# A change to a kernel

A Trainium2 kernel in raw Bass. Each change is traced through the code before it is run; then its result is given, and at the end why.

## The inputs

From the reference program:

~~~python
D_MODEL = 1024
BATCH = 1
SEQ = 1024
DEPTH = 1
D_MIX = D_MODEL
D_CONV = D_MIX // 2
CONV_GROUPS = 8
D_GLA = D_MIX - D_CONV
GLA_HEADS = 4
HEAD_V = D_GLA // GLA_HEADS
HEAD_K = HEAD_V // 2
D_GLA_K = GLA_HEADS * HEAD_K
GATE_RANK = 16
GATE_NORMALIZER = 16.0
CHUNK = 64
D_FF = 2816
CONV_WIDTH = 3
EPS = 1e-6
SPLIT_SIZES = (D_CONV, D_CONV, D_CONV,
               D_GLA_K, D_GLA_K, D_GLA, D_GLA,
               GATE_RANK, GATE_RANK)
D_IN = sum(SPLIT_SIZES)
N_MIXERS = 2
RMS_EPS = 1e-6
MLA_HEADS = 8
QK_NOPE_DIM = 128
QK_ROPE_DIM = 64
V_HEAD_DIM = 128
Q_LORA_RANK = 384
KV_LORA_RANK = 256
ROPE_THETA = 10000.0
Q_BLOCK = 128
MLA_WIDTH = MLA_HEADS * V_HEAD_DIM
MLA_QK_DIM = QK_NOPE_DIM + QK_ROPE_DIM
MLA_IN_WIDTH = Q_LORA_RANK + KV_LORA_RANK + QK_ROPE_DIM + MLA_WIDTH
HYENA_WIDTH = D_MODEL
HYENA_ORDER = 2
SHORT_CONV = 3
POS_EMB_DIM = 33
POS_BANDS = (POS_EMB_DIM - 1) // 2
FILTER_HIDDEN = 64
N_DIRS = 2
DECAY_TARGET = 1e-2
FAST_DECAY_PCT = 0.3
def setup_inputs(seed=0):
    out = dict(first_inputs(seed))
    for name, value in second_inputs(seed + 1).items():
        if name != "x":
            out[name + "_2"] = value
    return out
def setup_inputs(seed=0):
    import zlib
    import numpy as np
    out = dict(_drawn_inputs(seed))
    spreads = {}
    factors = {'gate_bias_fwd': 4.613,
     'gate_bias_bwd': 4.299,
     'l0_norm_2': 8.0,
     'l0_q_norm_2': 8.0,
     'l0_kv_norm_2': 8.0,
     'final_norm_2': 5.9}
    for name, (base, spread) in spreads.items():
        noise = np.random.default_rng([zlib.crc32(name.encode()), seed]).standard_normal(out[name].shape)
        drawn = base * np.exp(spread * noise) if base else spread * noise
        out[name] = jnp.asarray(drawn.astype(out[name].dtype))
    for name, factor in factors.items():
        out[name] = (out[name] * factor).astype(out[name].dtype)
    return out
~~~

## The kernel

This version passes the check below. Parts that the changes do not touch are left out, as marked.

~~~python
from contextlib import ExitStack
import concourse.bass as bass
from concourse import mybir
ACT = mybir.ActivationFunctionType
ALU = mybir.AluOpType
AX = mybir.AxisListType
F32 = mybir.dt.float32
F32R = mybir.dt.float32r
U8 = mybir.dt.uint8
P = 128
T = 1024
HT = 512
D = 1024
KT = D // P
TT = T // P
# ... lines 16 to 20 left out
DMA = 16
EPS = 1e-6
MH = 8
ROPE = 64
# ... lines 25 to 29 left out
STG = 2
U_CONV = 13
U_OUT = 25
U_FF = U_OUT + 16
SP = 5
NS = FT - SP
U_SW = U_FF + 2 * SP
U_DOWN = U_SW + 7 * NS
DK = FT // 2
DOWNS = 7 * DK
U_L0 = U_DOWN + DOWNS
# ... lines 41 to 44 left out
BY_ACT = (1, 2, 3, *range(U_OUT + 2, U_L0 + 4), *range(U_L0 + 5, U_L0 + 14))
# ... lines 46 to 53 left out
SW_TAKEN = [(q + back, part) for q in range(SP, FT + 1) for back, part in ((-1, "C22"), (-1, "C12"), (0, "C11"))
            if SP <= q + back < FT]
SW_TAKEN[0:2] = [(SP, "C22"), (SP, "C11")]
# ... lines 57 to 63 stand in the diff
E_CONV = U_CONV
E_OUT = U_OUT
E_L0 = E_OUT + 2 * KT
# ... lines 67 to 76 left out
def block_kernel(nc, xT, w_units, cols, w_gate, cos_t, sin_t, ident_t, mask_t, outT):
    ctx = ExitStack()
    with ctx:
# ... lines 80 to 83 left out
        def over(*tensors):
            with ExitStack() as s:
                return [s.enter_context(nc.sbuf_tensor(*t)) for t in tensors]
        mix = nc.dram_tensor("mix", (12 * P, T), F32, kind="Internal").ap()
        resid1 = nc.dram_tensor("resid1", (KT, P, T), F32, kind="Internal").ap()
        resid2 = nc.dram_tensor("resid2", (KT, P, T), F32, kind="Internal").ap()
# ... lines 90 to 104 left out
        rstd = sb("rstd", [P, T])
# ... lines 106 to 111 left out
        yo, = over(("yo", [P, KT, T], F32))
# ... lines 113 to 122 left out
        pth, ptl, vh, vl, pp = over(
            ("pth", [P, TT, HT], F32R), ("ptl", [P, TT, HT], F32R), ("vh", [P, TT, 2 * P], F32R),
            ("vl", [P, TT, 2 * P], F32R), ("pp", [P, 4, T], F32))
        y3, res = over(("y3", [P, KT, T], F32), ("res", [P, KT, T], F32))
        sb("region2", [P, 16 * T])
        yah, yal, cum, m01, lr, wg = over(
            ("yah", [P, 4, T], F32R), ("yal", [P, 4, T], F32R), ("cum", [P, HEADS, T], F32),
            ("m01", [P, T], F32), ("lr", [P, T], F32), ("wg", [P, HEADS, P], F32))
        spill, _y, sgo, _z, spv, scf, scb = over(
            ("spill", [P, 3, T], F32), ("pad3", [P, 4, T], F32), ("sgo", [P, T], F32), ("pad4", [P, HEADS, T], F32),
            ("spv", [P, NCH, P], F32), ("scf", [P, HT], F32), ("scb", [P, HT], F32))
        _i, rks, rkw = over(("pad15", [P, 4, T], F32), ("rks", [P, KT, 32], F32), ("rkw", [P, KT, 32], F32))
        _w, xr = over(("pad5", [P, 12, T], F32), ("xr", [P, 2, T], F32))
        uu, t3h, t3l, t4l, t1h, t1l, cc = over(
            ("uu", [P, 2, T], F32), ("t3h", [P, 4, HT], F32R), ("t3l", [P, 4, HT], F32R), ("t4l", [P, 4, HT], F32R),
# ... lines 138 to 146 stand in the diff
        _a, _b, knh, knl, rope, qpb = over(
            ("pad6", [P, 4, T], F32), ("pad7", [P, CT, T], F32), ("knh", [P, 2, T], F32R),
# ... lines 149 to 155 left out
        def bank(n):
            return psum[:, n, :]
        def slot(n):
            return psum[:, 2 * n:2 * n + 2, :].rearrange("p a b -> p (a b)")
        def in_slot(n):
            return wh[:, n], wl[:, n]
        EXTRA = ((wx[:, 0], wx[:, 1]), (wx[:, 2], wx[:, 3]))
# ... lines 163 to 167 left out
        SW_PLACES = {"P1": half_slot(2 * SP - 1, 0), "P2": half_slot(2 * SP - 1, 1),
                     "P6": half_slot(2 * SP, 0), "P5": half_slot(2 * SP, 1),
                     "P7": half_slot(2 * SP + 1, 0), "P4": half_slot(2 * SP + 1, 1), "P3": (sw3[:, 0:4], sw3[:, 4:8])}
        T0, T1 = slice(0, HT), slice(HT, T)
# ... lines 172 to 205 left out
        def product_unit(q, kind):
            return U_SW + SW_UNITS.index((q, kind))
        def product_done(q, kind):
            return U_SW + SW_ORDER.index((q, kind)) + 1
        def taken_after(q, part):
            return 2 * SP + SW_TAKEN.index((q, part)) + 1
        def snapped_after(q, n):
            return 3 * (q - SP) + n + 1
        def snap_place(q, n):
            return (root[:, T0], (root[:, T1], rstd[:, T0])[(q - SP) % 2], rstd[:, T1])[n]
        def made(name, piece):
            return 2 * SW_MADE.index(name) + piece + 1
# ... lines 218 to 223 stand in the diff
        def pair_stage(q, s):
            return wstage[:, (U_SW + s) % STG]
        def pair_staged(q, s):
            n = U_SW + 2 * (q - SP) + s
            return w_loaded[n % STG], DMA * (n // STG + 1)
# ... lines 229 to 232 left out
        def ring(u):
            return (u - U_L0 + 1) % RING
        def place(u):
            if u < U_OUT:
                return in_slot(u % RING)
            if u < U_FF + 5:
                return OUT_PLACES[u - U_OUT]
            if u < U_SW:
                return in_slot((u - U_FF + 2) % RING)
            if u < U_DOWN:
                return SW_PLACES[SW_UNITS[u - U_SW][1]]
# ... lines 244 to 250 stand in the diff
                return None
            if U_OUT + 3 <= u < U_OUT + 7:
                return U_OUT
            if u == U_OUT + 7:
                return U_OUT + 1
            if u in (U_OUT + 8, U_OUT + 9):
                return u - 6
            if u in (U_OUT + 10, U_OUT + 11):
                return U_OUT + 1
            if U_OUT + 12 <= u < U_FF + 5:
                return u - DEEP + 1
            if U_FF + 5 <= u < U_FF + 8:
                return u - 3
            if U_SW <= u < U_DOWN:
# ... lines 265 to 268 left out
            if U_DOWN <= u < U_DOWN + 4:
                return product_done(FT - 1, ("P1", "P6", "P5", "P2")[u - U_DOWN])
# ... lines 271 to 277 stand in the diff
        def dram_unit(u):
            return u if u < U_OUT + KT else u - KT if u < U_SW else u - KT - 5 * NS - (DOWNS - FT)
        def down_unit(p):
            return w_units[U_DOWN - KT - 5 * NS + p]
        def left_dram(s):
# ... lines 283 to 288 stand in the diff
            if k < CT:
                return ch[:, PART[k], :], cl[:, PART[k], :]
# ... lines 291 to 293 left out
        def last_out(m, half):
            return bank(7) if m == half == 0 else slot(m % 3)[:, half * HT:half * HT + HT]
# ... lines 296 to 316 left out
        w_loaded = [sem(f"w_loaded{i}") for i in range(STG)]
        w_high, w_split, w_act = sem("w_high"), sem("w_split"), sem("w_act")
        unit_done = sem("unit_done")
        col_in, const_in, tile_in = sem("col_in"), sem("const_in"), [sem(f"tile_in{k}") for k in range(KT)]
        ones_set, m01_set, pad_set = sem("ones_set"), sem("m01_set"), sem("pad_set")
        mask_set = sem("mask_set")
        h_hi, h_lo, sq_ready, sq_used = sem("h_hi"), sem("h_lo"), sem("sq_ready"), sem("sq_used")
        root_ready, rstd_ready, evac = sem("root_ready"), sem("rstd_ready"), sem("evac")
# ... lines 325 to 339 left out
        half_tile, norm_sum = sem("half_tile"), sem("norm_sum")
        xr_in = [[sem(f"xr_in{k}{half}") for half in range(2)] for k in range(2)]
        res_scaled, res_ready, res_out = sem("res_scaled"), sem("res_ready"), sem("res_out")
        sw_sum, sw_hi, sw_lo, sw_snap = sem("sw_sum"), sem("sw_hi"), sem("sw_lo"), sem("sw_snap")
        w_sum, val_taken, halves_done = sem("w_sum"), sem("val_taken"), sem("halves_done")
        up_evac, tap_sum, act_silu, a_mul = sem("up_evac"), sem("tap_sum"), sem("act_silu"), sem("a_mul")
# ... lines 346 to 351 stand in the diff
        y_even, y_odd = sem("y_even"), sem("y_odd")
        rope_in, rope_part, kp_sum, kp_hi, kp_lo = sem("rope_in"), sem("rope_part"), sem("kp_sum"), sem("kp_hi"), sem("kp_lo")
# ... lines 354 to 359 left out
        s_inv, p_ready, t_done, pt_hi, pt_lo = sem("s_inv"), sem("p_ready"), sem("t_done"), sem("pt_hi"), sem("pt_lo")
# ... lines 361 to 363 left out
        half_done, y_scaled = sem("half_done"), sem("y_scaled")
# ... lines 365 to 370 left out
        def wait(eng, s, v):
            if not isinstance(v, int) or v > 0:
                eng.wait_ge(s, v)
        PIECES = (
# ... lines 375 to 381 left out
        AHEAD = ("K0", "K1", "N0", "R0")
        FIRST = ("R0", "N0", "K0", "K1")
        PAIR = len(PIECES[0]) + len(PIECES[1])
        def order_of(pair, par):
            return OPENING if isinstance(pair, int) and pair == par == 0 else PIECES[par]
        def pieces(pair, par, step, place, last):
            base, found = pair * PAIR + (len(AHEAD) + len(PIECES[0]) * par), []
            order = order_of(pair, par)
            for j, (at, where, kind, bk) in enumerate(order):
                if (at, where) == (step, place) and not (last and par and kind in AHEAD):
                    before = max((k + 1 for k in range(j) if order[k][3] == bk), default=bk - 7)
# ... lines 393 to 400 left out
        def _(sync):
            def load(u, s, reuse):
                if reuse is not None:
                    sync.wait_ge(w_split, reuse)
                sync.dma_start(wstage[:, s], w_units[dram_unit(u)]).then_inc(w_loaded[s], DMA)
            load(1, 1, None)
            for b in range(0, KT, 4):
                sync.dma_start(wstage[:, 0, b:b + 4], w_units[dram_unit(2)][:, b:b + 4]).then_inc(w_loaded[0], DMA)
            for k in range(4, KT):
                sync.dma_start(xin[:, k, :], xT[k]).then_inc(tile_in[k], DMA)
            sync.dma_start(rks[:, :, :], w_units[0][:, :, 0:32]).then_inc(rank_in, DMA)
# ... lines 412 to 414 left out
            def load_unit(u):
                load(u, loads(u) % STG, u - STG + 1)
            def load_pair(q):
                sync.wait_ge(w_split, U_SW if q == SP else product_unit(q - 1, "P4") + 1)
                for s in range(2):
                    n = U_SW + 2 * (q - SP) + s
                    sync.dma_start(pair_stage(q, s), w_units[n - KT]).then_inc(w_loaded[n % STG], DMA)
# ... lines 422 to 453 left out
            for h in range(HEADS):
# ... lines 455 to 460 left out
                load_unit(U_CONV + 3 * h + 4)
                load_unit(U_CONV + 3 * h + 5)
                if h + 1 < HEADS:
                    load_q(h + 1)
                load_unit(U_CONV + 3 * h + 6)
# ... lines 466 to 477 stand in the diff
                else:
                    sync.wait_ge(w_split, U_DOWN + s - 4 + 1)
# ... lines 480 to 493 left out
            def load_right(i):
# ... lines 495 to 497 left out
                if n == 0:
                    sync.wait_ge(unit_done, product_done(FT - 1, "P6") if p < 8 else U_DOWN)
                elif n == 1:
                    sync.wait_ge(unit_done, U_DOWN)
# ... lines 502 to 507 left out
                else:
                    sync.wait_ge(unit_done, product_done(FT - 1, "P5") if p < 8 else product_done(FT - 1, "P2"))
# ... lines 510 to 519 stand in the diff
                load_unit(u)
            for q in range(SP, FT):
                load_pair(q)
                if SUMS <= q < SUMS + DK:
                    load_blocks(q - SUMS)
                if SUMS < q <= SUMS + DK:
                    store_sums(q - SUMS - 1)
            load_right(0)
            load_right(1)
            for s in range(DOWNS):
                load_left(s)
                if s + 2 < DK:
# ... lines 532 to 542 stand in the diff
                for k in ((0, 1, 2, 3, 4, 5, 6, 7), (3, 0, 4, 1, 5, 2, 6, 7))[part]:
                    sync.wait_ge(*finished(part, k))
                    sync.dma_start(outT[k, :, PARTS[part]], y3[:, k, PARTS[part]]).then_inc(out_half, DMA)
# ... lines 546 to 550 left out
        def _(pool):
# ... lines 552 to 561 left out
            def split_one(u):
                high, low = place(u)
                if u not in BY_ACT:
# ... lines 565 to 569 left out
                    pool.wait_ge(w_high, u - (u > U_L0 + 4) - sum(v < u for v in BY_ACT))
                else:
                    pool.wait_ge(w_act, BY_ACT.index(u) + 1)
                pool.tensor_tensor(low, stage(u), high.bitcast(F32), ALU.subtract).then_inc(w_split, 1)
            def key_differences(h):
# ... lines 575 to 579 left out
                for rows, last, signal in ((slice(0, CH), CH - 1, to_first), (slice(CH, P), 0, to_last)):
                    pool.tensor_tensor(ko3[rows], c3[rows, :, last:last + 1].to_broadcast([CH, NCH, CH]),
                                       c3[rows], ALU.subtract).then_inc(signal, 1)
# ... lines 583 to 617 left out
            for h in range(HEADS - 1):
                pool.wait_ge(yb_hi, h + 1)
                pool.tensor_tensor(ybl[:, h, :], cum[:, h, :], ybh[:, h, :].bitcast(F32),
                                   ALU.subtract).then_inc(yb_lo, 1)
            for u in range(U_OUT + 3, U_FF + 4):
# ... lines 623 to 634 stand in the diff
            for u in range(U_L0 + 5, NU):
                split_one(u)
            for part in (1, 2):
                t = PARTS[part]
                pool.wait_ge(rstd_ready, 5 + part)
# ... lines 640 to 643 left out
        def _(pe):
# ... lines 645 to 656 left out
            def first_units():
                for k in range(KT):
                    pe.wait_ge(h_hi, k + 1)
                    for u in (1, 2):
                        if k == 0:
                            pe.wait_ge(w_split, u)
# ... lines 663 to 767 left out
            def gla_norm(h):
                pe.wait_ge(osq_ready, h + 1)
                sums(slot(3), sq[:, 0, :]).then_inc(osum_done, 1)
# ... lines 771 to 783 left out
            for c in range(12):
                for k in range(KT):
# ... lines 786 to 788 left out
                    if k == 0:
                        pe.wait_ge(w_split, U_CONV + c + 1)
# ... lines 791 to 797 left out
            def out_half(half, m, ks):
                t = slice(half * HT, half * HT + HT)
                high, low = place(U_OUT + half * KT + m)
                if ks[0] == 0:
                    pe.wait_ge(w_split, U_OUT + half * KT + m + 1)
# ... lines 803 to 828 left out
            def next_layer(n, base, places, emptied, after, sum_bank):
                pe.wait_ge(*emptied(sum_bank))
# ... lines 831 to 837 stand in the diff
                    for k in range(KT):
                        if n == 1 and j == 0:
# ... lines 840 to 851 left out
                for k in range(KT):
                    pe.wait_ge(h_lo, KT + halves_before(n, 1) + k + 1)
# ... lines 854 to 866 left out
            def ff_unit(j, count):
                pe.wait_ge(w_split, count + (U_FF + 1))
                pe.wait_ge(up_evac, count - 3)
                unit(slot(j % 4), (j + 2) % RING, H)
            def fifth_unit(base, rooted, emptied):
                pe.wait_ge(w_split, base + 5)
# ... lines 873 to 880 left out
            for half in range(2):
                for j in (2 * SP - 2, 2 * SP - 1):
                    if not half:
                        pe.wait_ge(w_split, U_FF + j + 1)
# ... lines 885 to 889 left out
                mm.then_inc(halves_done, 1) if not half else None
            def product(q, kind):
                first, second, third = 4 * (q % 2), 4 * (q % 2) + 1, 4 * (q % 2) + 2
                pe.wait_ge(w_split, product_unit(q, kind) + 1)
# ... lines 894 to 904 left out
                high, low = SW_PLACES[kind]
# ... lines 906 to 927 left out
            def down(s):
                f, p = divmod(s, DK)
                high, low = left_place(s)
# ... lines 931 to 969 left out
            def piece(number, kind, bk, out_before, pair, par):
# ... lines 971 to 974 left out
                if bk == 6 and not (isinstance(pair, int) and pair < 0):
                    wait(pe, og_ready, pair * 4 + (2 * par - (1 if kind == "N1" else 0)))
# ... lines 977 to 992 left out
            for j in range(5, len(L0_SLOTS)):
# ... lines 994 to 998 left out
                pe.wait_ge(w_split, U_L0 + j + 1)
# ... lines 1000 to 1003 left out
                if j in (8, 9):
# ... lines 1005 to 1009 left out
                    sums(slot(3), (c_total, root[:, :])[j - 8]).then_inc(csum_done, 1)
            def scores(pair, par, n):
                c = pair * 16 + (8 * par + n)
                g, q = n // 4, slice(n % 4 * P, n % 4 * P + P)
                wait(pe, s_exp, c - 1)
# ... lines 1015 to 1021 left out
                elif n % 4 == 0:
                    wait(pe, piece_out, pair * PAIR + (len(AHEAD) + len(PIECES[0]) * par + (1 if par else 2) * g))
                    pe.wait_ge(qp_lo, pair * 4 + (2 * g + par + 1))
                for half in range(2):
# ... lines 1026 to 1028 left out
                    for m, (a, b) in enumerate(((qnh, knh[:, par]), (qnh, knl[:, par]), (qnl, knh[:, par]),
                                                ((qps, qpb)[par], kph), ((qps, qpb)[par], kpl))):
                        mm = pe.matmul(slot(n % 2)[:, t], a[:, g, q], b[:, t], start=m == 0, stop=m == 4)
                        if (half, m) == (0, 0) and (n == unit_last(pair, par) or (n == 6 and par == 0)):
                            mm.then_inc(unit_done, 1)
                mm.then_inc(s_done, 1)
            def unit_last(pair, par):
                return 4 if isinstance(pair, int) and pair == par == 0 else 3
# ... lines 1037 to 1048 stand in the diff
                for k in range(TT):
                    for m, (w, x) in enumerate(((vh, pth), (vh, ptl), (vl, pth))):
                        mm = pe.matmul(bank(6), w[:, k, e], x[:, k, :], start=k == 0 and m == 0,
                                       stop=k == TT - 1 and m == 2)
# ... lines 1053 to 1061 left out
            def head_pair(pair, first, last):
                for par in range(2):
                    for n in range(8):
                        scores(pair, par, n)
                        before = (pair, 0) if par else (pair - 1, 1)
# ... lines 1067 to 1078 left out
                        if last and (par, n) in FILL_AT:
                            k = FILL_AT.index((par, n))
                            if k == 0:
                                pe.wait_ge(w_split, U_LAST + 1)
# ... lines 1083 to 1089 left out
            def first_heads(m, ks):
                pe.wait_ge(w_split, U_LAST + m + 1)
# ... lines 1092 to 1110 left out
            for m in range(2, KT - 2):
                pe.wait_ge(w_split, U_LAST + m + 1)
# ... lines 1113 to 1134 left out
            for part in range(3):
                t = PARTS[part]
                for m in (KT - 2, KT - 1):
                    if part == 0:
                        pe.wait_ge(w_split, U_LAST + m + 1)
# ... lines 1140 to 1154 left out
        def _(act):
            act.dma_start(col[:, :], cols).then_inc(col_in, DMA)
            for k in range(4):
                act.dma_start(xin[:, k, :], xT[k]).then_inc(tile_in[k], DMA)
            def high_and_square(src, gain, k, t, used, meanwhile=None):
                act.activation(hh[:, k, t], src, ACT.Copy, scale=col[:, gain + k:gain + k + 1]).then_inc(h_hi, 1)
                if meanwhile is not None:
                    weight_high(meanwhile)
# ... lines 1163 to 1173 stand in the diff
                act.wait_ge(half_sum, count)
                take_root(root[:, half * HT:half * HT + HT], bank(n), D, 0, half_root)
            weight_high(1)
# ... lines 1177 to 1180 left out
            weight_high(3)
            act.wait_ge(norm_sum, 1)
            act.wait_ge(ones_set, 1)
            take_root(root[:, :], slot(0), D, 0, root_ready)
            def gate_logs(g):
# ... lines 1186 to 1189 left out
                else:
                    act.wait_ge(rstd_ready, 1)
# ... lines 1192 to 1230 left out
            def conv_high(j):
                act.wait_ge(conv_sum, j * 3 + 3)
                act.activation(yah[:, j, :], conv[:, :], ACT.Copy).then_inc(ya_hi, 1)
# ... lines 1234 to 1451 left out
            for q in range(SP + 1, FT):
# ... lines 1453 to 1460 left out
                early = q < SP + 3
# ... lines 1462 to 1494 left out
            def phase_done(f, m):
                act.wait_ge(*((down_done, 3 * f + m + 1) if m < 3 else (unit_done, U_DOWN + DK * (f + 1))))
            def taken(f, m):
                to = (m, T1) if f == 0 else (4 + m, T0) if f == 1 else (m, T0) if f == 2 else (4 + m, T1)
                phase_done(f, m)
                act.activation(yo[:, to[0], to[1]], bank(down_bank(f, m)), ACT.Copy).then_inc(y_even, 1)
            def squared(half, m):
# ... lines 1502 to 1510 left out
                act.activation(sq[:, m % 2, t] if m else root[:, t], yo[:, m, t], ACT.Square).then_inc(fsq_ready, 1)
            def residual_moved(k):
                residual_tile(2, 0, k, C_L0)
                act.dma_start(resid2[k, :, T0], yo[:, k, T0]).then_inc(res_out, DMA)
                if k + 2 < KT:
                    act.dma_start(xr[:, k % 2, T0], resid1[k + 2, :, T0]).then_inc(xr_in[k % 2][0], DMA)
            for s in range(7, DOWNS):
# ... lines 1518 to 1522 left out
                if s == 2 * DK:
                    act.wait_ge(res_out, 2 * KT * DMA)
                    for j in range(2):
                        act.wait_ge(act_out[j], FT // 2 * DMA)
                    first_residuals(resid1)
# ... lines 1528 to 1532 left out
                if s == 5 * DK + 5:
                    squared(0, 6)
                    squared(0, 7)
# ... lines 1536 to 1557 stand in the diff
            act.dma_start(sint[:, :], sin_t).then_inc(rope_in, DMA)
            for k in range(KT):
                residual_tile(2, 1, k, C_L0)
            norm_root(2, 1, 0)
            weight_high(U_L0 + 5)
            for n in range(CT):
# ... lines 1564 to 1567 left out
                if n >= 2:
                    weight_high(U_L0 + 4 + n)
# ... lines 1570 to 1576 left out
            act.activation(kph[:, :], yo[:, 1, :], ACT.Copy).then_inc(kp_hi, 1)
# ... lines 1578 to 1580 left out
            for n in range(2):
# ... lines 1582 to 1584 left out
                for k in (range(QT), range(QT, CT))[n]:
                    act.wait_ge(c_norm, k + 1)
                    if k == 0:
                        act.wait_ge(res_out, 4 * KT * DMA)
                    act.activation(ch[:, k, :], c_tile(k), ACT.Copy).then_inc(c_hi, 1)
# ... lines 1590 to 1594 left out
            def piece(number, kind, bk, out_before, pair, par):
                if kind[0] == "R":
                    g = int(kind[1])
                    act.wait_ge(qp_sum, pair * 2 + (3 if kind in AHEAD else 2))
                    for q in (qps, qpb):
                        act.activation(q[:, g, :], rope[:, 0, :], ACT.Copy).then_inc(qp_hi, 1)
# ... lines 1601 to 1609 left out
                act.activation(out, bank(bk), ACT.Copy).then_inc(piece_hi, 1)
# ... lines 1611 to 1643 left out
            def head_pair(pair, first, last):
                for par in range(2):
                    before = (pair, 0) if par else (pair - 1, 1)
# ... lines 1647 to 1724 left out
        def _(dve):
# ... lines 1726 to 1833 left out
            def states(h):
# ... lines 1835 to 1837 left out
                for n in range(NCH - 1):
                    for way, rows, c, to in ((0, slice(0, CH), n, n + 1),
# ... lines 1840 to 1842 left out
                        dve.scalar_tensor_tensor(spv[rows, to, :], spv[rows, c, :],
                                                 dec[rows, h % 2, c:c + 1], chunk_kv(c)[rows, :], ALU.mult,
                                                 ALU.add).then_inc(state_step, 1)
# ... lines 1846 to 1873 left out
            dve.tensor_tensor(ybl[:, HEADS - 1, :], cum[:, HEADS - 1, :], f32(ybh[:, HEADS - 1, :]),
                              ALU.subtract).then_inc(yb_last, 1)
            def add_squares(out, src, m, signal, count):
                if m == 0:
                    dve.tensor_copy(out, src).then_inc(signal, 1)
                else:
                    dve.wait_ge(signal, count)
                    dve.tensor_tensor(out, out, src, ALU.add).then_inc(signal, 1)
            def out_added(half, m):
# ... lines 1883 to 1886 left out
                dve.tensor_tensor(root[:, t], root[:, t], sq[:, m % 2, t], ALU.add).then_inc(acc_step, 1)
            def residual_tile(n, half, k, post, gain):
                t = slice(half * HT, half * HT + HT)
                before = halves_before(n, half)
                low = lambda k: low_of(yo[:, k, t], gain, k, t, KT + before + k + 1)
                if k == 0:
                    dve.wait_ge(half_rstd, 2 * n - 1 + half)
                dve.scalar_tensor_tensor(yo[:, k, t], yo[:, k, t], col[:, post + k:post + k + 1],
                                         rstd[:, t], ALU.mult, ALU.mult).then_inc(res_scaled, 1)
# ... lines 1896 to 1903 stand in the diff
                    dve.tensor_tensor(root[:, t], root[:, t], sq[:, k % 2, t], ALU.add).then_inc(sq_used, 1)
                if k > 1:
                    squares(k - 1)
                if k == KT - 1:
                    low(k)
                    squares(k)
            def norm_inverse(n, half):
                t = slice(half * HT, half * HT + HT)
                dve.wait_ge(root_ready, 2 * n + half)
                dve.reciprocal(rstd[:, t], root[:, t]).then_inc(rstd_ready, 1)
# ... lines 1914 to 1932 left out
            def half_scaled(out, half, signal):
                t = slice(half * HT, half * HT + HT)
                dve.tensor_tensor(out[:, t], bank(half), rstd[:, t], ALU.mult).then_inc(signal, 1)
# ... lines 1936 to 1938 left out
            dve.wait_ge(rstd_ready, 3)
            dve.wait_ge(res_out, 2 * KT * DMA)
            def ff_parts(p):
                return cc[:, 0, :], cc[:, 1 + p % 2, :]
            def projected(p, s):
                dve.wait_ge(unit_done, U_FF + 2 * p + s + 1)
# ... lines 1945 to 1948 left out
            def taps(p, s, nth):
# ... lines 1950 to 1952 left out
                for n in (0, 2):
# ... lines 1954 to 1956 left out
                    dve.scalar_tensor_tensor(part[:, to], uu[:, 1 - s, of], tap(n), part[:, to], ALU.mult,
                                             ALU.add).then_inc(tap_sum, 1)
# ... lines 1959 to 1998 left out
            def block_sums(i):
                low, high = sum_set(i)
# ... lines 2001 to 2007 left out
            def left_low(s):
                high, low = left_place(s)
# ... lines 2010 to 2085 left out
            for q in range(SP + 1, FT):
# ... lines 2087 to 2103 left out
                early = q < SP + 3
# ... lines 2105 to 2127 left out
            def phase_done(f, m):
                dve.wait_ge(*((down_done, 3 * f + m + 1) if m < 3 else (unit_done, U_DOWN + DK * (f + 1))))
            def joined(f, m):
                k, t, before = {3: (m, T0, 8 + m), 4: (4 + m, T0, 4 + m), 5: (m, T1, m)}[f]
                phase_done(f, m)
                dve.wait_ge(y_even, before + 1)
                dve.tensor_tensor(yo[:, k, t], yo[:, k, t], bank(down_bank(f, m)), ALU.add).then_inc(y_odd, 1)
            def added(half, m):
# ... lines 2136 to 2138 left out
                    dve.wait_ge(acc_step, (KT - 1) * (2 + half) + m - 1)
                dve.tensor_tensor(root[:, t], root[:, t], sq[:, m % 2, t], ALU.add).then_inc(acc_step, 1)
# ... lines 2141 to 2146 stand in the diff
                if f == 4 and p in (8, 9, 10):
                    added(0, p - 7)
# ... lines 2149 to 2159 left out
                if s in HALF_AT:
                    residual_tile(2, 0, HALF_AT.index(s), C_FPOST, C_L0)
# ... lines 2162 to 2166 left out
            dve.tensor_copy(yo[:, 5, T1], bank(down_bank(6, 1))).then_inc(y_odd, 1)
            phase_done(6, 3)
            dve.wait_ge(y_even, 13)
# ... lines 2170 to 2179 stand in the diff
            dve.wait_ge(rstd_ready, 5)
            def rotate(src, cosv, sinv, out, tmp, parts, count, signal, mid):
# ... lines 2182 to 2185 left out
                dve.tensor_tensor(out, out, tmp, ALU.add).then_inc(signal, 1)
            dve.wait_ge(unit_done, U_L0 + 1)
            dve.wait_ge(half_tile, 2)
            half_scaled(acc[:, :], 1, evac)
            def key_taken():
                q = ROPE // 2
                dve.wait_ge(res_out, 4 * KT * DMA)
                dve.wait_ge(unit_done, U_L0 + CT)
# ... lines 2194 to 2200 left out
            for n in range(CT):
                if n == CT - 1:
                    key_taken()
                if n:
                    dve.wait_ge(unit_done, U_L0 + (n + 1 if n < CT - 1 else CT + 1))
# ... lines 2206 to 2210 left out
                else:
                    dve.wait_ge(cacc_step, n)
                    dve.tensor_tensor(total, total, sq[:, n % 2, :], ALU.add).then_inc(cacc_step, 1)
            def gate_tile(m):
                dve.wait_ge(unit_done, U_L0 + 7 + m)
# ... lines 2216 to 2226 left out
            dve.tensor_tensor(kpl[:, :], yo[:, 1, :], f32(kph[:, :]), ALU.subtract).then_inc(kp_lo, 1)
            dve.wait_ge(kp_lo, 1)
            for n in range(2):
# ... lines 2230 to 2237 left out
                for k in tiles:
                    dve.wait_ge(c_hi, k + 1)
                    dve.tensor_tensor(cl[:, k, :], c_tile(k), f32(ch[:, k, :]), ALU.subtract).then_inc(c_lo, 1)
# ... lines 2241 to 2244 left out
            def low(dst, src, high_, count, wait, signal):
                dve.wait_ge(wait, count)
                dve.tensor_tensor(dst, src, f32(high_), ALU.subtract).then_inc(signal, 1)
# ... lines 2248 to 2255 left out
            def one_low(q, half, high, highs, lows):
                dve.wait_ge(qp_hi, high)
                for a, b in zip(highs, lows):
                    low = dve.tensor_tensor(q[b:b + 32, half, :], rope[a:a + 32, 0, :], f32(q[a:a + 32, half, :]),
                                            ALU.subtract)
                low.then_inc(qp_lo, 1)
# ... lines 2262 to 2283 left out
            def maxima(pair, par, n):
                c = pair * 16 + (8 * par + n)
                dve.wait_ge(s_done, c + 1)
                dve.reduce_max(stat[:, n % 4, 0:1], slot(n % 2), AX.X).then_inc(s_max, 1)
# ... lines 2288 to 2290 left out
            def inverse_sum(pair, par, n):
                c = pair * 16 + (8 * par + n)
                dve.wait_ge(s_exp, c + 1)
# ... lines 2294 to 2301 stand in the diff
                wait(dve, head_out[g], pair * (2 * DMA) + DMA * par)
                t = slice(g * HT, g * HT + HT)
                dve.tensor_tensor(root[:, t], bank(6), rstd[:, t], ALU.mult).then_inc(og_ready, 1)
            def head_pair(pair, first, last):
                for par in range(2):
                    before = (pair, 0) if par else (pair - 1, 1)
# ... lines 2308 to 2347 left out
            for m in range(KT - 2):
                dve.wait_ge(unit_done, U_LAST + m + 1)
                dve.wait_ge(*residual_in(m))
                if m:
                    dve.tensor_tensor(y3[:, m, :], slot(m % 3), res[:, m, :], ALU.add).then_inc(evac, 1)
                else:
                    dve.tensor_tensor(y3[:, 0, 0:HT], last_out(0, 0), res[:, 0, 0:HT], ALU.add)
                    dve.tensor_tensor(y3[:, 0, HT:T], last_out(0, 1), res[:, 0, HT:T], ALU.add).then_inc(evac, 1)
# ... lines 2356 to 2500 left out
~~~

## The check

Each version is built for the chip and then run in the instruction-level simulator with its race detector on. The run must end, and the outputs must be finite and agree with the reference within bounds. A version can fail by a data race, a semaphore race, a deadlock, NaN or inf, wrong values, a read of memory that it has not written, or a refusal by the build. The simulator fills memory that was never written with NaN and refuses most reads of bytes that still belong to an earlier tile. The race detector takes semaphore waits and drains, with what follows from them, as order. Queue order serves between TensorE's matmuls and transposes, except in the row-tile case below; on another engine it does not order a compute instruction's write after an earlier compute instruction's read, whatever the distance. It also counts as data races, when nothing orders them, two engines on one PSUM bank and 32-partition quadrant, reads included; two matmuls from different row tiles of one tiling mode into one bank and quadrant; and two Pool instructions in which different Q7 cores both read or both write the same 16 partitions, the cores being counted from each operand's start partition. A wait on an engine's compute instruction covers its earlier compute instructions. Most reads of SBUF or PSUM bytes last written under another tensor's name are refused, padding included.

## Change 1, to the kernel above

~~~diff
--- before.py
+++ after.py
@@ -57,7 +57,7 @@
 SW_MADE = ("T1", "T3", "B11", "B21", "T2", "T4", "B22")
 SW_RIGHT = {"P1": "B11", "P2": "B21", "P3": "B22", "P4": "T4", "P5": "T1", "P6": "T2", "P7": "T3"}
 LEFT_AT = ((0, 0), (1, 0), (1, 1), (0, 1))
-SUMS = SP + 3
+SUMS = SP + 5
 HALF_AT = tuple(5 * DK + n for n in (9, 10, 12, 13, 15, 16, 18, 19))
 PART = (3, 4, 0, 1, 2)
 L0_SLOTS = (0, 1, 2, 3, 0, 1, 2, 3, 0, 1, 2, 3, 0, 1)
@@ -138,9 +138,10 @@
             ("t1h", [P, 4, HT], F32R), ("t1l", [P, 4, HT], F32R), ("cc", [P, 3, T], F32))
         _g, t3f, t4f, _h, t1f = over(("pad13", [P, 4, T], F32), ("t3f", [P, 4, HT], F32), ("t4f", [P, 4, HT], F32),
                                      ("pad14", [P, 2, T], F32), ("t1f", [P, 4, HT], F32))
+        early, = over(("early", [P, 2, 8, P], F32R))
         _j, late = over(("pad16", [P, 8, T], F32), ("late", [P, 8, HT], F32))
         _x, wx = over(("pad8", [P, 8, T], F32), ("wx", [P, 4, 8, P], F32R))
-        kw, = over(("kw", [P, KT, ROPE], F32))
+        _k, kw = over(("pad17", [P, 4, T], F32), ("kw", [P, KT, ROPE], F32))
         kph, kpl, cost, sint, cl, cq, acc = over(
             ("kph", [P, T], F32R), ("kpl", [P, T], F32R), ("cost", [P, T], F32), ("sint", [P, T], F32),
             ("cl", [P, CT, T], F32R), ("cq", [P, CT, T], F32), ("acc", [P, T], F32))
@@ -218,6 +219,8 @@
         def loads(u):
             return u if u < U_SW else u - 5 * NS - DOWNS
         def stage(u):
+            if u == U_L0:
+                return t4f[:, 2:4, :].rearrange("p a (b c) -> p (a b) c", c=P)
             return wstage[:, loads(u) % STG]
         def staged(u):
             return w_loaded[loads(u) % STG], DMA * (loads(u) // STG + 1)
@@ -244,7 +247,7 @@
             if u < U_L0:
                 return left_place(u - U_DOWN)
             if u < U_L0 + 4:
-                return (EXTRA[0], EXTRA[1], in_slot(2), in_slot(1))[u - U_L0]
+                return ((early[:, 0], early[:, 1]), EXTRA[1], in_slot(2), in_slot(1))[u - U_L0]
             return in_slot(ring(u))
         def place_free(u):
             if u <= RING:
@@ -271,7 +274,7 @@
             if U_DOWN <= u < U_L0:
                 return u - 3
             if U_L0 <= u < U_L0 + 4:
-                return (U_DOWN + 6 * DK, U_DOWN + 6 * DK, U_DOWN, U_L0 - 2)[u - U_L0]
+                return (None, U_DOWN + 6 * DK, U_DOWN, U_L0 - 2)[u - U_L0]
             if u in (U_L0 + 5, U_L0 + 6, U_L0 + 7):
                 return U_L0 + (0, 4, 3)[u - U_L0 - 5]
             return u - RING + 1
@@ -283,6 +286,10 @@
             f, p = divmod(s, DK)
             part, upper = ((0, 0), (1, 1), (0, 0), (0, 1), (1, 0), (0, 1), (1, 1))[f]
             return (down_unit if f in (0, 5, 6) else down_sums.__getitem__)(DK * upper + p)[:, 4 * part:4 * part + 4]
+        def residual_place(half, k):
+            return xr[:, k % 2, T1 if half and k // 2 % 2 == 0 else T0]
+        def residual_loaded(n, half, k):
+            return xr_in[k % 2][half], DMA * (4 * (n - 1) + k // 2 + 1)
         def halves_before(n, half):
             return 2 * KT * (n - 1) + KT * half
         def head_parts(k):
@@ -346,6 +353,7 @@
         act_out = [sem(f"act_out{j}") for j in range(2)]
         a_hi, a_lo, down_done = sem("a_hi"), sem("a_lo"), sem("down_done")
         sums_made = sem("sums_made")
+        early_high, early_low = pad_set, halves_done
         left_in, sums_in, sums_out = (q_in, k_in, v_in, const_in), spilled[0], spilled[1]
         def left_loaded(s):
             return left_in[s % 4], DMA * ((2 * HEADS, 2 * HEADS, HEADS, 3)[s % 4] + s // 4 + 1)
@@ -466,12 +474,16 @@
                 if h + 1 < HEADS:
                     load_v(h + 1)
             load_unit(U_OUT + 4)
-            def move_residual(n, half, k, source, dest):
-                t = slice(half * HT, half * HT + HT)
-                sync.wait_ge(res_ready, halves_before(n, half) + k + 1)
-                sync.dma_start(dest[k, :, t], yo[:, k, t]).then_inc(res_out, DMA)
-                if k + 2 < KT:
-                    sync.dma_start(xr[:, k % 2, t], source[k + 2, :, t]).then_inc(xr_in[k % 2][half], DMA)
+            def more_residuals(n, source):
+                sync.wait_ge(res_ready, halves_before(n, 1))
+                for k in (2, 3):
+                    sync.dma_start(residual_place(1, k), source[k, :, T1]).then_inc(xr_in[k % 2][1], DMA)
+            def move_residual(n, k, source, dest):
+                sync.wait_ge(res_ready, halves_before(n, 1) + k + 1)
+                sync.dma_start(dest[k, :, T1], yo[:, k, T1]).then_inc(res_out, DMA)
+                if k + 4 < KT:
+                    sync.wait_ge(*residual_loaded(n, 1, k + 2))
+                    sync.dma_start(residual_place(1, k + 4), source[k + 4, :, T1]).then_inc(xr_in[k % 2][1], DMA)
             def load_left(s):
                 if s < 4:
                     sync.wait_ge(w_split, product_unit(FT - 1, "P4") + 1)
@@ -510,10 +522,12 @@
                 source, half = ((p, 1), (p, 0), (DK + p, 0), (DK + p, 1))[n]
                 sync.dma_start((right_x, right_z, right_w, right_y)[n][p], acts[source, :, half * HT:half * HT + HT])\
                     .then_inc(tile_in[i % DEEP], DMA)
-            for u in range(U_OUT + 5, U_FF + 6):
+            for u in range(U_OUT + 5, U_FF + 5):
                 load_unit(u)
+            more_residuals(1, xT)
+            load_unit(U_FF + 5)
             for k in range(KT):
-                move_residual(1, 1, k, xT, resid1)
+                move_residual(1, k, xT, resid1)
                 if k == 3:
                     load_unit(U_FF + 6)
             for u in range(U_FF + 7, U_SW):
@@ -532,11 +546,18 @@
                     load_right(s + 2)
                 if 5 <= s < 5 + 3 * DK:
                     load_right(DK + s - 5)
-            load(U_L0, loads(U_L0) % STG, U_L0 - 2)
-            for u in range(U_L0 + 1, U_L0 + 7):
+                if s == 4 * DK + 9:
+                    sync.wait_ge(sw_sum, KT + 4 + 4 * DK)
+                    sync.dma_start(stage(U_L0), w_units[dram_unit(U_L0)]).then_inc(w_loaded[loads(U_L0) % STG], DMA)
+            load_unit(U_L0 + 1)
+            load(U_L0 + 2, loads(U_L0 + 2) % STG, U_L0)
+            more_residuals(2, resid1)
+            for u in range(U_L0 + 3, U_L0 + 6):
                 load_unit(u)
             for k in range(KT):
-                move_residual(2, 1, k, resid1, resid2)
+                move_residual(2, k, resid1, resid2)
+                if k == 1:
+                    load_unit(U_L0 + 6)
             for u in range(U_L0 + 7, NU):
                 load_unit(u)
             for part in range(2):
@@ -623,12 +644,12 @@
                 split_one(u)
             pool.wait_ge(half_root, 2)
             split_one(U_FF + 4)
-            pool.wait_ge(w_split, U_L0)
-            for u in range(U_L0, U_L0 + 4):
+            pool.wait_ge(w_split, U_L0 + 2)
+            for u in range(U_L0 + 2, U_L0 + 4):
                 split_one(u)
             pool.wait_ge(half_root, 4)
             pool.wait_ge(*staged(U_L0 + 4))
-            pool.wait_ge(unit_done, U_DOWN)
+            pool.wait_ge(unit_done, U_L0)
             pool.tensor_tensor(kw[:, :, :], stage(U_L0 + 4)[:, :, 0:ROPE],
                                col[:, C_L0:C_L0 + KT].unsqueeze(2).to_broadcast([P, KT, ROPE]), ALU.mult).then_inc(w_split, 1)
             pool.wait_ge(h_lo, 5 * KT)
@@ -831,7 +852,7 @@
                 if n == 2:
                     norm_sum_half(n, 0, sum_bank)
                 for j in range(4):
-                    pe.wait_ge(w_split, base + j + 1)
+                    pe.wait_ge(*((early_low, 2) if n == 2 and j == 0 else (w_split, base + j + 1)))
                     pe.wait_ge(*emptied(2 * j))
                     if n == 2 and j == 3:
                         pe.wait_ge(root_ready, 2 * n)
@@ -1037,12 +1058,14 @@
             def turn(pair, par, n):
                 c = pair * 16 + (8 * par + n)
                 pe.wait_ge(p_ready, c + 1)
-                wait(pe, pt_lo, c)
+                before = pair * 32 + 2 * (8 * par + n)
                 for k in range(TT):
+                    if k in (0, TT // 2):
+                        wait(pe, pt_lo, before - (k == 0))
                     mm = pe.transpose(slot(2)[:, k * P:(k + 1) * P], pp[:, n % 4, k * P:(k + 1) * P], idn[:, :])
                 mm.then_inc(t_done, 1)
             def weigh(pair, par, g, out_before):
-                pe.wait_ge(pt_lo, pair * 16 + (8 * par + 4 * g + 4))
+                pe.wait_ge(pt_lo, pair * 32 + 2 * (8 * par + 4 * g + 4))
                 pe.wait_ge(piece_out, out_before)
                 wait(pe, og_ready, pair * 4 + (2 * par + g))
                 e = slice(par * P, par * P + P)
@@ -1163,11 +1186,11 @@
                 if k >= 3:
                     act.wait_ge(sq_used, used + k - 2)
                 act.activation(sq[:, k % 2, t] if k else root[:, t], src, ACT.Square).then_inc(sq_ready, 1)
-            def weight_high(u):
+            def weight_high(u, signal=None, by=1):
                 act.wait_ge(*staged(u))
                 if place_free(u) is not None:
                     act.wait_ge(unit_done, place_free(u))
-                act.activation(place(u)[0], stage(u), ACT.Copy).then_inc(w_act, 1)
+                act.activation(place(u)[0], stage(u), ACT.Copy).then_inc(signal or w_act, by)
             def take_root(out, src, count, eps, signal):
                 act.activation(out, src, ACT.Sqrt, bias=epsc[:, eps:eps + 1], scale=1.0 / count).then_inc(signal, 1)
             def half_roots(half, n, count):
@@ -1536,22 +1559,23 @@
                     taken(4, 3)
                 if s == 5 * DK + 7:
                     half_roots(0, KT - 1, 3)
+                if s == 5 * DK:
+                    weight_high(U_L0, early_high)
                 for k in range(KT):
                     if s == min(HALF_AT[k] + 1, HALF_AT[-1]):
                         residual_moved(k)
             for m in range(4):
                 squared(1, m)
-            for j in range(2):
-                weight_high(U_L0 + j)
             taken(6, 0)
             squared(1, 4)
             taken(6, 2)
             squared(1, 5)
+            weight_high(U_L0 + 1, w_act, 2)
             squared(1, 6)
             squared(1, 7)
-            weight_high(U_L0 + 2)
             norm_root(2, 0, 6)
             half_roots(1, 7, 4)
+            weight_high(U_L0 + 2)
             weight_high(U_L0 + 3)
             act.wait_ge(unit_done, U_L0)
             act.dma_start(cost[:, :], cos_t).then_inc(rope_in, DMA)
@@ -1896,8 +1920,8 @@
                 if k:
                     low(k - 1)
                 dve.wait_ge(res_scaled, before + k + 1)
-                dve.wait_ge(xr_in[k % 2][half], DMA * (4 * (n - 1) + k // 2 + 1))
-                dve.tensor_tensor(yo[:, k, t], yo[:, k, t], xr[:, k % 2, t], ALU.add).then_inc(res_ready, 1)
+                dve.wait_ge(*residual_loaded(n, half, k))
+                dve.tensor_tensor(yo[:, k, t], yo[:, k, t], residual_place(half, k), ALU.add).then_inc(res_ready, 1)
                 def squares(k):
                     dve.wait_ge(sq_ready, KT + before + k + 1)
                     dve.wait_ge(sq_used, (KT - 1) * (2 * n - 1 + half) + k - 1)
@@ -2141,6 +2165,9 @@
             for s in range(7, DOWNS):
                 a_low(s)
                 f, p = divmod(s, DK)
+                if s == 5 * DK + 1:
+                    dve.wait_ge(early_high, 2)
+                    dve.tensor_tensor(place(U_L0)[1], stage(U_L0), f32(place(U_L0)[0]), ALU.subtract).then_inc(early_low, 1)
                 if f == 4 and p in (4, 5):
                     for m in ((0, 1), (2, 3))[p - 4]:
                         joined(3, m)
@@ -2170,10 +2197,12 @@
             dve.tensor_tensor(yo[:, 7, T1], yo[:, 7, T1], bank(down_bank(6, 3)), ALU.add).then_inc(y_odd, 1)
             for m in range(4, KT):
                 added(1, m)
-            norm_inverse(2, 0)
+            dve.wait_ge(w_act, BY_ACT.index(U_L0 + 1) + 1)
+            dve.tensor_tensor(place(U_L0 + 1)[1], stage(U_L0 + 1), f32(place(U_L0 + 1)[0]), ALU.subtract).then_inc(w_split, 2)
             half_inverse(1, 4)
             for k in range(KT):
                 residual_tile(2, 1, k, C_FPOST, C_L0)
+            norm_inverse(2, 0)
             dve.wait_ge(half_done, 2)
             half_scaled(acc[:, :], 0, half_tile)
             norm_inverse(2, 1)
@@ -2294,8 +2323,10 @@
                 dve.reciprocal(stat[:, n % 4, 3:4], stat[:, n % 4, 2:3]).then_inc(s_inv, 1)
             def turned(pair, par, n):
                 q = slice(n % 4 * P, n % 4 * P + P)
-                low(ptl[:, :, q], slot(2).rearrange("p (k q) -> p k q", k=TT), pth[:, :, q],
-                    pair * 16 + (8 * par + n + 1), pt_hi, pt_lo)
+                for half in range(2):
+                    k = slice(TT // 2 * half, TT // 2 * half + TT // 2)
+                    low(ptl[:, k, q], bank(4 + half).rearrange("p (k q) -> p k q", k=TT // 2), pth[:, k, q],
+                        pair * 16 + (8 * par + n + 1), pt_hi, pt_lo)
             def gated(pair, par, g):
                 dve.wait_ge(pv_done, pair * 4 + (2 * par + g + 1))
                 dve.wait_ge(gate_in[g], pair * (2 * DMA) + DMA * (par + 1))
~~~

### Trace

1. Hunks in order:
 - `SUMS` goes from SP+3 to SP+5.
 - New `early` at the overlay base, and `kw` moved 16 KiB up.
 - `stage(U_L0)` is now half of `t4f`, `place(U_L0)` is `early`, and `place_free(U_L0)` is None.
 - New `residual_place` and `residual_loaded` over `xr` and `xr_in`.
 - `early_high` and `early_low` alias `pad_set` and `halves_done`.
 - Sync: `more_residuals`, a new `move_residual`, and reordered loads.
 - Pool: starts splitting at U_L0+2, and `kw` waits for U_L0.
 - PE: first-unit wait, and `turn`/`weigh` counts on `pt_lo` doubled.
 - ACT: `weight_high` gains a signal and amount, and its calls move.
 - DVE: `residual_place`, early low, low of U_L0+1, `norm_inverse(2, 0)` later, `turned` in two halves.

2. Loop bounds of `SUMS`. With FT=22, SP=5, DK=11, SUMS is 10. Block loads run for q=10..20. Stores run for q=11..21, indices 0..10. The loop `range(SP, FT)` ends at 21, so all eleven stores are issued. The last one fits exactly.

3. Addresses from the overlay base. `uu` 0-8 KiB, `t3h` 8-16, `t3l`/`t3f` 16-24, `t4l`/`t4f` 24-32, `t1h` 32-40, `t1l`/`t1f` 40-48, `cc` 48-60. `early` is 2*8*128*4 = 8 KiB at 0-8. `kw` is 2 KiB at 16-18. `stage(U_L0)` is 2*512*4 = 4 KiB at 28-32, viewed as [P, 8, 128], the weight shape. `xr` is 48-56. No high-water mark rises, because `cc` already ends at 60.

4. Does `kw` land on live bytes? Its write now has `pool.wait_ge(unit_done, U_L0)`, so every down product on PE is done with `t3l`. Later `cl` (16-36 KiB) covers it. `cl` is written after `key_taken`, which waits `unit_done, U_L0 + CT`, after the fifth unit that uses `kw`. `kph` and `kpl` over `early` likewise come after that. Both closed.

5. Count of `w_split`. Unit U_L0 adds none; U_L0+1 adds 2, from U_L0 to U_L0+2. Pool then waits `U_L0 + 2` and resumes with U_L0+2. PE for j=0 waits `early_low` at 2, one from the half units' `mm.then_inc(halves_done, 1)` and one from DVE. For j=1 it waits U_L0+2, met by the double increment. `w_act` adds 2 at U_L0+1, which replaces the missing one, so `BY_ACT.index` stays right.

6. Stage semaphores. U_L0 and U_L0+2 share one `w_loaded`. The load of U_L0+2 waits `w_split` at U_L0. DVE does the early low at s=56, after `early_high`, which ACT raised after `staged(U_L0)`. The later `a_low` work of s=57..76 is on DVE after that, so the earlier load was observed if those lows raise `w_split`; that line is left out. The load of U_L0+3 waits U_L0+2, hence the split of U_L0+1 in its slot. U_L0+4 waits U_L0+3, hence the split of U_L0+2.

7. Is `t4f` free when the DMA writes at s=53? The wait is `sw_sum` at 8+4+44 = 56. The lines that raise `sw_sum` in the down phase are left out; nothing printed contradicts it.

8. Deadlock around the moved calls? ACT does `weight_high(U_L0 + 1)` after `squared(1, 5)`; its load needs only `w_split` at U_L0. DVE makes its low after `added(1, 7)`, which needs `squared(1, 7)`, later on ACT but not blocked by that low. ACT's highs of U_L0+2 and +3 follow `half_roots(1, 7, 4)`. The load of +3 needs the DVE low, which has no dependence on these. `norm_inverse(2, 0)` writes `rstd[:, T0]` while residual half 1 uses T1. No cycle appears.

9. Transposed halves. DVE raises `pt_lo` twice per block. For c=5, `turn` waits 9 for bank 4 and 10 for bank 5. For c=0 it waits -1 and 0, both skipped. `low` waits `pt_hi` before each half, so ACT's read is finished as well. `weigh` after four blocks waits 8. Consistent.

10. `xr` bytes. Half 1 uses T1 for k=0,1,4,5 and T0 for k=2,3,6,7. `more_residuals` waits `res_ready` at 8 (n=1) or 24 (n=2), so all half-0 reads of T0 are done. k=4 overwrites k=0's place after `res_ready` counted k=0. Bytes are safe.

11. The `xr_in` semaphores. For half 1, k=0,2,4,6 all raise `xr_in[0][1]`. DVE waits `DMA * (4 * (n - 1) + k // 2 + 1)`: 16 for k=0 and 32 for k=2 at n=1; 80 and 96 at n=2. Previously k=2 was loaded only after `res_ready` counted k=0, so k=0's load had been waited for. Now `more_residuals(n, source)` waits only `res_ready, halves_before(n, 1)`, a count of half-0 tiles. Those tiles waited on `xr_in[·][0]`, never on `xr_in[·][1]`.

12. Is the first half-1 load ordered before k=2 by something else? It must come from `first_residuals`, issued by ACT as `first_residuals(resid1)` shows; its body is left out. The Trainium skill's DMA page says completion is not FIFO, that engines finish independently, and that two DMAs in flight sharing one semaphore can fill each other's count. So 16 on `xr_in[0][1]` can consist of parts of k=0 and k=2. `move_residual` does guard k+4 with `sync.wait_ge(*residual_loaded(n, 1, k + 2))`, but nothing printed gives the k=2,3 loads the like for k=0,1. The first DVE wait on `xr_in[0][1]` follows in half 1, after the point Sync waited on.

13. Weighing. The counts, places and waits of the weight path hold as far as printed. The weak point is k=0 and k=2 (and k=1 and k=3) on one semaphore with no order between their increments, present already at n=1. The body of `first_residuals` is the remaining uncertainty. The forecast is a semaphore race on `xr_in[·][1]`.

Verdict before the run: it fails with a semaphore race (chance of passing: 32 in 100).

### Result

The version failed with a data race.

~~~text
RaceCondition: Single-core race (core 0)
READ(rstd) without proper synchronization with prior op WRITE(rstd) which is DVE instruction #1053, but this READ is only synchronized with DVE instructions through #1050.
Prior Instruction I-14758 : DVE Reciprocal wait:S[root_ready]>=4 out=[dt.float32@rstd_set:[[1024, 128], [1, 512]]] in=[dt.float32@root_set:[[1024, 128], [1, 512]]]  update:S[rstd_ready]++1
Current Instruction I-14760 : DVE TensorTensor wait:S[half_done]>=2 out=[dt.float32@acc_set:[[1024, 128], [1, 512]]] in=[dt.float32@psum_set:[[4096, 128], [1, 512]], dt.float32@rstd_set:[[1024, 128], [1, 512]]] op=AluOpType.mult  update:S[half_tile]++1
~~~

## Trying a fix

The message names two DVE instructions. I-14758, DVE instruction #1053, is the reciprocal in `norm_inverse(2, 0)`: it waits for `root_ready` at 4 and writes half a row of `rstd`. I-14760 is the multiply in `half_scaled(acc[:, :], 0, half_tile)`, which reads that half; what it has waited for covers DVE only through #1050. The change moved `norm_inverse(2, 0)` from before the `residual_tile(2, 1, k, ...)` loop to behind it. Formerly the loop's waits on later DVE signals, such as `res_scaled`, covered the reciprocal. Now only `half_done` at 2 stands between, and queue order on DVE does not cover a read after a write. The repair needs a wait on `rstd_ready`: 3 stands after layer 1 and 5 after `norm_inverse(2, 1)`, so this one makes 4. The other half already waits for 5.

~~~diff
--- before.py
+++ after.py
@@ -2205,4 +2205,5 @@
             norm_inverse(2, 0)
             dve.wait_ge(half_done, 2)
+            dve.wait_ge(rstd_ready, 4)
             half_scaled(acc[:, :], 0, half_tile)
             norm_inverse(2, 1)
~~~

The wait at 4 can be met only once the reciprocal of `norm_inverse(2, 0)` has signalled, so the multiply reads finished bytes. The signal comes from an earlier instruction of the same queue, so no cycle arises, and no count or space changes. The remaining risk is a fault that the stop hid, such as in the new `pt_lo` counts of the attention part, which runs later. Chance of passing: 77 in 100.

The patched version passed the check.

The pass confirms the cause: with the reciprocal's own count awaited, the race is gone and no other fault shows in the check, though the patched version was not run on a chip. The wait cures the fault and keeps the whole change, the later place of `norm_inverse(2, 0)` included. The forecast's risks on `xr_in` and `pt_lo` did not show.

## Why change 1 failed

The deciding rule is in the Trainium skill's VectorE page: the DRAIN does not make a same-engine read-after-write safe; a copy of the tail of a tile just written read about the writer's last 32 bf16 columns stale. Here the read covers all 512 columns written, so that measurement does not show that this read would be stale on a chip.

The trace in hindsight. Step 8 visited the moved call, but for deadlock and for the halves of `rstd` alone: "`norm_inverse(2, 0)` writes `rstd[:, T0]` while residual half 1 uses T1." It did not look at the next reader on the same engine. The hunk prints `norm_inverse(2, 0)`, `dve.wait_ge(half_done, 2)` and `half_scaled(acc[:, :], 0, half_tile)` in a row, and `half_scaled` prints its read of `rstd[:, t]`. Those lines show a read with no wait for the reciprocal's own signal before it. The lines that raise `half_done` are left out; that its count of 2 does not cover the reciprocal is settled by the message.

Steps 11 to 13 forecast a semaphore race on `xr_in[k % 2][1]` from the `more_residuals` loads. The patched version passes with those loads unchanged, so the check finds no such race; the body of `first_residuals` is not printed, so what orders them stays open. Step 13's "with no order between their increments" said more than the printed lines do.

Step 6 rightly left its conclusion conditional on the lows of s=57..76 raising `w_split`, since that line is not printed.

To carry over. When a VectorE or ScalarE instruction is moved closer to a reader of its output on the same engine, check that a wait or a drain between them still covers the writer, since the waits of the instructions that formerly stood between may have been the only order.
